# A change to a kernel

A Trainium2 kernel in raw Bass. Each change is traced through the code before it is run; then its result is given, and at the end why.

## The inputs

From the reference program:

~~~python
D_MODEL = 1024
BATCH = 1
SEQ = 512
DEPTH = 1
DEC_BATCH = 1
DEC_SEQ = 1024
PAST_LEN = 128
HEAD_DIM = 64
N_HEADS = D_MODEL // HEAD_DIM
A_HEADS = N_HEADS // 2
A_KV_HEADS = 2
A_GROUP = A_HEADS // A_KV_HEADS
A_RADIUS = 128
B_HEADS = N_HEADS - A_HEADS
B_DILATIONS = ((128, 1), (512, 4), (2048, 16))
A_WIDTH = A_HEADS * HEAD_DIM
A_KV_WIDTH = A_KV_HEADS * HEAD_DIM
B_WIDTH = B_HEADS * HEAD_DIM
MIX_WIDTH = A_WIDTH + B_WIDTH
IN_WIDTH = A_WIDTH + 2 * A_KV_WIDTH + 3 * B_WIDTH
N_EXPERTS = 16
N_GROUPS = 4
EXPERTS_PER_GROUP = N_EXPERTS // N_GROUPS
TOP_K = 2
D_EXPERT = 256
D_SHARED = 256
DEEPNORM_ALPHA = (2 * DEPTH) ** 0.25
DEEPNORM_BETA = (8 * DEPTH) ** -0.25
LN_EPS = 1e-5
RMS_EPS = 1e-6
kernel_name = "hybrid_bidir_window_dilated_moe_encoder"
_drawn_inputs = setup_inputs
def setup_inputs(seed: int = 0) -> dict:
    key = jax.random.key(seed)
    ks = jax.random.split(key, 22)
    nrm = jax.random.normal
    f32 = jnp.float32
    col_scale = jnp.concatenate([
        jnp.ones((A_WIDTH + A_KV_WIDTH,), f32),
        jnp.full((A_KV_WIDTH,), DEEPNORM_BETA, f32),
        jnp.ones((2 * B_WIDTH,), f32),
        jnp.full((B_WIDTH,), DEEPNORM_BETA, f32)])
    return {
        "x_prompt": nrm(ks[0], (BATCH, SEQ, D_MODEL), f32),
        "x_sample": nrm(ks[1], (DEC_BATCH, DEC_SEQ, D_MODEL), f32),
        "w_in": nrm(ks[2], (DEPTH, D_MODEL, IN_WIDTH), f32) * D_MODEL ** -0.5 * col_scale,
        "sink_a": nrm(ks[3], (DEPTH, A_HEADS), f32),
        "norm_a": 1.0 + 0.02 * nrm(ks[4], (DEPTH, A_WIDTH), f32),
        "norm_b": 1.0 + 0.02 * nrm(ks[5], (DEPTH, B_WIDTH), f32),
        "w_out": nrm(ks[6], (DEPTH, MIX_WIDTH, D_MODEL), f32) * MIX_WIDTH ** -0.5 * DEEPNORM_BETA,
        "ln1_g": 1.0 + 0.02 * nrm(ks[7], (DEPTH, D_MODEL), f32),
        "ln1_b": 0.02 * nrm(ks[8], (DEPTH, D_MODEL), f32),
        "w_router": nrm(ks[9], (D_MODEL, N_EXPERTS), f32) * D_MODEL ** -0.5,
        "router_bias": 0.01 * nrm(ks[10], (N_EXPERTS,), f32),
        "w_gate": nrm(ks[11], (DEPTH, N_EXPERTS, D_MODEL, D_EXPERT), f32) * D_MODEL ** -0.5,
        "w_up": nrm(ks[12], (DEPTH, N_EXPERTS, D_MODEL, D_EXPERT), f32) * D_MODEL ** -0.5,
        "w_down": nrm(ks[13], (DEPTH, N_EXPERTS, D_EXPERT, D_MODEL), f32) * D_EXPERT ** -0.5 * DEEPNORM_BETA,
        "ws_gate": nrm(ks[14], (DEPTH, D_MODEL, D_SHARED), f32) * D_MODEL ** -0.5,
        "ws_up": nrm(ks[15], (DEPTH, D_MODEL, D_SHARED), f32) * D_MODEL ** -0.5,
        "ws_down": nrm(ks[16], (DEPTH, D_SHARED, D_MODEL), f32) * D_SHARED ** -0.5 * DEEPNORM_BETA,
        "ln2_g": 1.0 + 0.02 * nrm(ks[17], (DEPTH, D_MODEL), f32),
        "ln2_b": 0.02 * nrm(ks[18], (DEPTH, D_MODEL), f32),
    }
def setup_inputs(seed=0):
    import zlib
    import numpy as np
    out = dict(_drawn_inputs(seed))
    spreads = {}
    factors = {}
    for name, (base, spread) in spreads.items():
        noise = np.random.default_rng([zlib.crc32(name.encode()), seed]).standard_normal(out[name].shape)
        drawn = base * np.exp(spread * noise) if base else spread * noise
        out[name] = __import__('jax').numpy.asarray(drawn.astype(out[name].dtype))
    for name, factor in factors.items():
        out[name] = (out[name] * factor).astype(out[name].dtype)
    return out
~~~

## The kernel

This version passes the check below. Parts that the changes do not touch are left out, as marked.

~~~python
import numpy as np
import concourse.bass as bass
from concourse import mybir
from contextlib import ExitStack
FP32 = mybir.dt.float32
FP32R = mybir.dt.float32r
I32 = mybir.dt.int32
U32 = mybir.dt.uint32
ALU = mybir.AluOpType
ACT = mybir.ActivationFunctionType
AX = mybir.AxisListType
P = 128
D = 1024
KD = D // P
SEQS = ((0, 512), (512, 1024))
TOKENS = 1536
TILES = TOKENS // P
HD = 64
PAIRS = 4
OW = HD + 2
NE = 16
NGRP = 4
DE = 256
# ... lines 24 to 33 left out
SLOT_TILES = (2 * TOKENS + NE * (RT - 1)) // RT // 2 * 2 + 2
# ... lines 35 to 37 left out
COLS = SLOT_TILES * 2
THIRD = 2 * TILES // 3
# ... lines 40 to 42 left out
GT = 512
# ... lines 44 to 57 stand in the diff
    slopes = np.exp2(-8.0 * h / 16).astype(np.float32)
    p = np.arange(P)[:, None]
    hd8 = np.float32(8.0)
    def table(step, ok, slope, mult=None):
# ... lines 62 to 75 left out
    row = np.zeros((P, 512), np.float32)
# ... lines 77 to 84 left out
def encoder_layer(nc, x, w_in, sink, norm_a, norm_b, w_out, ln1_g, ln1_b, w_router, router_bias,
                  w_gate, w_up, w_down, ws_gate, ws_up, ws_down, ln2_g, ln2_b,
                  tab_a, tab_1, tab_2, const, out):
    vb_d = nc.dram_tensor("vb_scratch", (TOKENS, 512), FP32, kind="Internal").ap()
    vb1_d = nc.dram_tensor("vb1_scratch", (TOKENS, 512), FP32, kind="Internal").ap()
# ... lines 90 to 95 stand in the diff
            return ctx.enter_context(nc.sbuf_tensor(name, list(shape), I32))
        def cut(tensor):
            at = [0]
            def take(*dims):
                n = int(np.prod(dims))
                v = tensor[:, at[0]:at[0] + n]
                at[0] += n
                assert at[0] <= tensor.shape[1], (tensor.name, at[0])
                if len(dims) == 2:
                    v = v.rearrange("p (a b) -> p a b", b=dims[1])
                if len(dims) == 3:
                    v = v.rearrange("p (a b c) -> p a b c", b=dims[1], c=dims[2])
                return v
            def move(word):
                at[0] = word
            return take, move
        keep = ctx.enter_context(nc.sbuf_tensor("keep", [P, 1089], FP32))
        take, _ = cut(keep)
# ... lines 114 to 121 left out
        gains = take(KD)
# ... lines 123 to 137 left out
        def split_pair(stack, name, words):
            return [stack.enter_context(nc.sbuf_tensor(name + part, [P, words], FP32R))
                    for part in ("_hi", "_lo")]
        def whole(t, w):
# ... lines 142 to 148 stand in the diff
            with ExitStack() as part:
                Q4_t = part.enter_context(nc.sbuf_tensor("Q4", [P, 2 * GT], FP32R))
# ... lines 151 to 156 left out
            with ExitStack() as part:
                wv_hi, wv_lo = split_pair(part, "w_v", KD * 640)
                a_work = part.enter_context(nc.sbuf_tensor("a_work", [P, 3 * D + KD * 640], FP32))
                take, _ = cut(a_work)
# ... lines 161 to 166 stand in the diff
            tB_t = phase.enter_context(nc.sbuf_tensor("tB", [P, 2 * 256 + 2 * 384], FP32))
            Q0_t = phase.enter_context(nc.sbuf_tensor("Q0", [P, 4 * GT], FP32R))
            KB_t = phase.enter_context(nc.sbuf_tensor("KB", [P, 2 * TOKENS], FP32R))
            Q1_t = phase.enter_context(nc.sbuf_tensor("Q1", [P, 4 * GT], FP32R))
            KA, KB = (t[:].rearrange("p (h n) -> p h n", h=2) for t in (KA_t, KB_t))
# ... lines 172 to 176 left out
            b_work = phase.enter_context(nc.sbuf_tensor("b_work", [P, 7088], FP32))
# ... lines 178 to 181 left out
            probT = take(2, 384)
# ... lines 183 to 205 stand in the diff
            mR = take(2, 8)
# ... lines 207 to 241 stand in the diff
            cmp_ = take(TILES, NE)
# ... lines 243 to 264 left out
            spare = take(COLS)
            steps = take(STEPS)
# ... lines 267 to 281 stand in the diff
        zjunk = take(D)
# ... lines 283 to 287 left out
        bank = [ctx.enter_context(nc.psum_tensor(f"bank{b}", [P, 512], FP32)) for b in range(8)]
# ... lines 289 to 295 stand in the diff
            lg_made lg_ready lgexp_done
# ... lines 297 to 301 left out
        S = {n: ctx.enter_context(nc.semaphore(n)) for n in names}
# ... lines 303 to 347 left out
        BLOCKS = [(0, g) for g in range(3)] + [(k, g) for g in range(3) for k in (1, 2)]
# ... lines 349 to 361 left out
        HEAD = [(0, 0, 8, 0, 4), (2, 0, 3, 5, 7), (1, 0, 8, 8, 12), (2, 3, 8, 13, 18)]
        PLAN = proj_plan(HEAD + [(3, 0, 8, 19, 23), (4, 0, 8, 24, 29), (5, 0, 8, 31, 40), (6, 0, 8, 41, 51), (7, 0, 8, 52, 61),
                                 (8, 0, 8, 62, 71)])
        PLAN_LAST = proj_plan(HEAD + [(3, 0, 8, 19, 22), (4, 0, 8, 23, 28), (5, 0, 8, 30, 46)])
# ... lines 366 to 389 left out
        def _(sp):
# ... lines 391 to 447 left out
            def dup(n, what, g, slot, keys):
                wait("proj_ready", n + 1)
                cols = slice(GT * g, GT * g + GT)
                for half in range(2):
                    rows = slice(HD * half, HD * half + HD)
                    for part in range(2):
# ... lines 454 to 457 left out
                        else:
# ... lines 459 to 464 stand in the diff
                sp.dma_start(rbias, router_bias.partition_broadcast(P)).then_inc(S["wr_loaded"], 16)
                for c in range(2):
                    sp.dma_start(nsink[:, c:8:2], sink[4 * c:4 * c + 4].partition_broadcast(P),
                                 allow_slow_non_contiguous=True).then_inc(S["wr_loaded"], 16)
# ... lines 469 to 489 stand in the diff
            sp.dma_start(tA, tab_a[0]).then_inc(S["ta_loaded"], 16)
# ... lines 491 to 509 left out
            def pair(i, last):
# ... lines 511 to 522 left out
                wait("qk_made", i * UNITS + 16)
# ... lines 524 to 534 stand in the diff
                    sp.dma_start(tA, tab_a[i + 1]).then_inc(S["ta_loaded"], 16)
                dup_pair(3, i)
# ... lines 537 to 550 stand in the diff
# ... lines 551 to 554 left out
# ... lines 555 to 567 stand in the diff
                store_o(7, i)
                if not last:
# ... lines 570 to 572 left out
# ... lines 573 to 581 stand in the diff
                store_o(8, i)
            od_ld, xr_ld = (S["od_ld0"], S["od_ld1"]), (S["xr_ld0"], S["xr_ld1"])
            for i in range(PAIRS):
# ... lines 585 to 591 stand in the diff
                    sp.dma_start(raw_gu[:, k, f], w.rearrange("(k p) f -> p k f", p=P)[:, k, :])\
                      .then_inc(S["wg_ld1" if half else "wg_ld0"], 16)
            def load_raw_d(w):
                sp.dma_start(raw_d, w.rearrange("(k p) n -> p k n", p=P)).then_inc(S["wd_ld"], 16)
            def c_step(t, s, ok):
                if ok(2) and not (isinstance(t, int) and t < 2):
# ... lines 598 to 617 stand in the diff
# ... lines 618 to 620 left out
            for q in range(EARLY):
                for h in range(2):
# ... lines 623 to 633 stand in the diff
# ... lines 634 to 638 left out
            sp.wait_ge(S["wg_lo"], KD)
# ... lines 640 to 684 left out
        def _(pe):
# ... lines 686 to 690 left out
            def three(o, w_hi, w_lo, x_hi, x_lo, first, last):
                nc.tensor.matmul(o, w_hi, x_hi, start=first, stop=False)
                nc.tensor.matmul(o, w_hi, x_lo, start=False, stop=False)
                return nc.tensor.matmul(o, w_lo, x_hi, start=False, stop=last)
# ... lines 695 to 786 left out
            def proj_steps(g, i, last):
                for n, k in (PLAN_LAST if last else PLAN).get(g, []):
                    if k == 0:
                        pe.wait_ge(S["proj_ready"], GROUPS * i + (PRE + (1 if n == 1 else 0 if n == 2 else n - 1)))
                        if n in (1, 6, 7):
                            pe.wait_ge(S["wq_lo"], i * 6 + (8, 10, 12)[(1, 6, 7).index(n)])
                    what, group, slot = PROJ[n]
# ... lines 794 to 829 stand in the diff
# ... lines 830 to 877 left out
            def rt(t, first=False):
# ... lines 879 to 881 left out
                for k in range(KD):
                    last = nc.tensor.matmul(bank[4][:, 0:NE], x1T[:, k, :], w_rt[:, k, :],
# ... lines 884 to 905 stand in the diff
                    c_step(2 * i + 4 + s, s, lambda d: True, 4)
# ... lines 907 to 1026 left out
        def _(act):
# ... lines 1028 to 1049 left out
            def w_split(n, w):
                act.wait_ge(S["wraw_ld"], n * 32 + 32)
# ... lines 1052 to 1057 stand in the diff
                act.wait_ge(S[f"wv_ld{k}"], 32)
                copy(wv_hi[:, 640 * k:640 * k + 640], raw_v[:, k, :]).then_inc(S["wv_hi"], 1)
            for t in range(TILES):
# ... lines 1061 to 1063 left out
                if t == 4:
# ... lines 1065 to 1070 stand in the diff
            for n in range(PRE - 1):
                if n in (1, 2, 3):
                    act.wait_ge(S["dup_done"], 64 * n)
                if n == 4:
                    act.wait_ge(S["dup_q"], 128)
# ... lines 1076 to 1092 left out
            def results(q, i):
# ... lines 1094 to 1107 stand in the diff
                    if g == (0 if i else 2):
                        act.wait_ge(S["dup_done"], 64 * (i * 3 + (4 if i else 3)))
                        act.wait_ge(S["dup_q"], 128 * (i * 6 + (1 if i else 2)))
# ... lines 1111 to 1115 left out
                    if g in splits(last):
                        m = splits(last)[g]
# ... lines 1118 to 1133 stand in the diff
            def merge_exp(t):
                act.wait_ge(S["merge_need"], t + 1)
                nc.scalar.activation(mD, mD, ACT.Exp).then_inc(S["merge_exp"], 1)
            def squares(t, s, junk=bank[7][:]):
                act.wait_ge(S["merged"], t + 1)
# ... lines 1139 to 1153 left out
            def high(dst, at, step, banks, sem, rows=P):
                view = dst[:].rearrange("p (k c) -> p k c", c=step)[:, at // step:at // step + KD,
# ... lines 1156 to 1164 stand in the diff
            def x1t(t, banks=bank[2:4]):
                act.wait_ge(S["x1T_made"], t + 1)
                two_banks(x1T, banks, S["x1T_ready"])
            def store_x1(t, s):
                act.wait_ge(S["x1_ready"], t + 1)
                act.dma_start(x1_t[t], x1s[:, s, :]).then_inc(S["x1_st1" if s else "x1_st0"], 16)
            def xg_high(q, half, n, banks=bank[2:4]):
                act.wait_ge(S["xgT_made"], 2 * q + half + 1)
# ... lines 1173 to 1186 stand in the diff
                if ok(-1) and ok(0):
                    store_x1(t - 1, 1 - s)
            def gu_high(n_k, k, w):
                nc.scalar.activation(w[0][:, bass.ds(k * 512, 512)], raw_gu.rearrange("p k f -> p (k f)")
                                     [:, bass.ds(k * 512, 512)], ACT.Copy).then_inc(S["wg_hi"], 1)
            x1_t = x1_d.rearrange("(t p) d -> t p d", p=P)
            exps(0, 0, False)
            exps(1, 0, False)
# ... lines 1195 to 1207 stand in the diff
                    c_step(2 * i + 4 + s, s, lambda d: True)
# ... lines 1209 to 1331 left out
        def _(dve):
# ... lines 1333 to 1351 left out
            def proj_low(n, b, mod4):
# ... lines 1353 to 1355 left out
                V.tensor_tensor(lo, sums, plain(hi), ALU.subtract).then_inc(S["proj_ready"], 1)
            xt(0)
            xt(1)
            for k in range(KD):
# ... lines 1360 to 1370 stand in the diff
                    w_split(2, w_k)
            def bias(u, i, last):
                kind, half, q_hi, q_lo, k, n, tab, v = kinds[u]
                if u in (0, 24, 32):
                    dve.wait_ge(S[("ta_loaded", "t1_loaded", "t2_loaded")[kind]], i * 16 + 16)
# ... lines 1376 to 1383 left out
            def pT(u, i):
# ... lines 1385 to 1388 left out
                else:
                    for c, (r, _) in enumerate(v):
# ... lines 1391 to 1401 stand in the diff
                    if (at := unit_at(g + 2, i, last)) is not None:
# ... lines 1403 to 1407 left out
                    for n in range(LAST_GROUPS if last else GROUPS - 1):
                        if end[n] == g - 1:
                            proj_low(GROUPS * i + (PRE + n), (PROJ_BANK_LAST if last else PROJ_BANK)[n], PROJ[n][0] == "k")
# ... lines 1411 to 1420 stand in the diff
                                dve.wait_ge(S["wr_loaded"], 64)
# ... lines 1422 to 1429 left out
            def low(dst, hi, at, step, banks, sem, rows=P):
                dv, hv = (a[:].rearrange("p (k c) -> p k c", c=step)[:, at // step:at // step + KD,
                                                                   at % step:at % step + rows]
                          for a in (dst, hi))
                for c in range(2):
                    last = V.tensor_tensor(dv[:, 4 * c:4 * c + 4, :],
# ... lines 1436 to 1444 stand in the diff
                dve.wait_ge(xr_ld[s], n)
                for c in range(2):
                    last = V.scalar_tensor_tensor(res[:, 512 * c:512 * c + 512], xr[:, s, 512 * c:512 * c + 512],
                                                  ALPHA, banks[c][:], ALU.mult, ALU.add)
                last.then_inc(S["res_done"], 1)
            def ln1_stats(t, s):
                dve.drain()
                for c in range(2):
                    V.bn_stats(bst[:, c, :], res[:, 512 * c:512 * c + 512])
                dve.drain()
                V.bn_aggr(mv[:, s, :], bst.rearrange("p a b -> p (a b)")).then_inc(S["ln_var"], 1)
            def ln1_apply(t, s, n):
                dve.wait_ge(S["ln_rstd"], t + 1)
                if n is not None:
                    dve.wait_ge(x1_st[s], n)
                    dve.wait_ge(S["x1T_made"], t - 1)
                V.scalar_tensor_tensor(res, res, mv[:, s, 0:1], ln1g, ALU.subtract, ALU.mult)
                dve.drain()
                V.scalar_tensor_tensor(x1s[:, s, :], res, rstd[:, s, :], ln1b, ALU.mult, ALU.add)\
                 .then_inc(S["x1_ready"], 1)
# ... lines 1465 to 1487 left out
            def merge_rows(t, s, parts=(0, 1, 2)):
# ... lines 1489 to 1495 left out
                if 2 in parts:
# ... lines 1497 to 1499 left out
                    V.tensor_tensor(om_of(t, s)[:, 512:1024], om_of(t, s)[:, 512:1024], junk2, ALU.add).then_inc(S["merged"], 1)
            def xg_low(q, half, n, banks=bank[2:4]):
                dve.wait_ge(S["xg_hi"], 2 * q + half + 1)
                hi, lo = xg_of(n)
# ... lines 1504 to 1519 stand in the diff
                    ln1_stats(t - 1, 1 - s)
                    ln1_apply(t - 1, 1 - s, None if isinstance(t, int) and t < 3 else (m + s - 1) * 16)
            bias(0, 0, False)
            bias(1, 0, False)
# ... lines 1524 to 1530 stand in the diff
                    c_step(2 * i + 4 + s, s, i + 2, lambda d: True)
# ... lines 1532 to 1801 left out
        def _(pool):
# ... lines 1803 to 1807 left out
            def c_step(t, s, ok, k=None):
                if ok(2):
                    pool.wait_ge(S["squares"], t + 3)
                    rsqrt(rms[:, s, :], ssq[:, s, :], eps_rms).then_inc(S["rms_rstd"], 1)
                if ok(-1):
                    pool.wait_ge(S["ln_var"], t)
                    rsqrt(rstd[:, 1 - s, :], mv[:, 1 - s, 1:2], eps_ln).then_inc(S["ln_rstd"], 1)
                if k is not None:
                    pool.wait_ge(S["wg_hi"], k + 1)
                    w = bass.ds(k * 512, 512)
                    G.tensor_tensor(gu1[1][:, w], raw_gu.rearrange("p k f -> p (k f)")[:, w],
                                    plain(gu1[0][:, w]), ALU.subtract).then_inc(S["wg_lo"], 1)
# ... lines 1820 to 1831 left out
                    end.then_inc(S["q_placed"], 1)
# ... lines 1833 to 1841 stand in the diff
                    c_step(2 * i + 4 + s, s, lambda d: True, 2 * i + 2 + s)
# ... lines 1843 to 1929 left out
~~~

## The check

Each version is built for the chip and then run in the instruction-level simulator with its race detector on. The run must end, and the outputs must be finite and agree with the reference within bounds. A version can fail by a data race, a semaphore race, a deadlock, NaN or inf, wrong values, a read of memory that it has not written, or a refusal by the build. The simulator fills memory that was never written with NaN and refuses most reads of bytes that still belong to an earlier tile.

## Change 1, to the kernel above

~~~diff
--- before.py
+++ after.py
@@ -44,14 +44,16 @@
 PRE = 6
 GROUPS = 9
 LAST_GROUPS = 6
-WO_UNITS = (36, 37, 38, 39, 40, 41, 42, 43, 50, 51, 52, 53, 54, 55, 56, 57)
-MERGES = (46, 57, 62)
-OT_UNIT = 55
-OP_UNIT = 58
-OP_UNITS = 14
-WARM = range(35, 55)
-WARM_BANK = 6
-OT0 = 10752
+WO_LOADS = (14, 16, 18, 20, 31, 33, 35, 37)
+MERGES = (46, 51, 56, 61)
+SQUARES = (51, 56, 61, 66)
+SCALED = (53, 58, 67, 70)
+OT_UNITS = (55, 67)
+OP_PLAN = {58 + n // 2: tuple((0, m) for m in (n, n + 1)) for n in range(0, 16, 2)}
+OP_PLAN.update({69 + n // 2: tuple((1, m) for m in (n, n + 1)) for n in range(0, 6, 2)})
+OP_REST = 6
+RES_UNIT = 66
+EARLY_OP = 2
 BIG = 3.0e38
 def constants():
     h = np.arange(1, 17, dtype=np.float32)
@@ -90,6 +92,7 @@
     o_d = nc.dram_tensor("o_scratch", (TOKENS, 3 * PAIRS * 2 * OW), FP32, kind="Internal").ap()
     x1_d = nc.dram_tensor("x1_scratch", (TOKENS, D), FP32, kind="Internal").ap()
     acc_d = nc.dram_tensor("acc_scratch", (TOKENS + 2 * P, D), FP32, kind="Internal").ap()
+    wo_d = nc.dram_tensor("wo_scratch", (P, 2 * KD * D), FP32, kind="Internal").ap()
     ctx = ExitStack()
     with ctx:
         def isb(name, *shape):
@@ -142,7 +145,7 @@
             return t[:].rearrange("p (k c) -> p k c", c=w)
         def plain(a):
             return a.bitcast(FP32)
-        RAW = 2 * D + KD * D
+        GU = KD * 2 * DE
         with ExitStack() as phase:
             xT_t = phase.enter_context(nc.sbuf_tensor("xT", [P, 2 * KD * TOKENS], FP32R))
             xT = xT_t[:].rearrange("p (g s k n) -> p g s k n", g=3, s=2, k=KD)
@@ -161,6 +164,10 @@
                 xin = take(2, D)
                 vst = take(2, 512)
                 raw_v = take(KD, 640)
+                take, move = cut(a_work)
+                move(3 * D)
+                wo_raw = [take(D) for _ in range(2)]
+                wo_s = [take(D) for _ in range(2)]
             KA_t = phase.enter_context(nc.sbuf_tensor("KA", [P, 2 * TOKENS], FP32R))
             tA_t = phase.enter_context(nc.sbuf_tensor("tA", [P, 2 * 384], FP32))
             stage = split_pair(phase, "stage", GT)
@@ -183,23 +190,19 @@
             ost = [take(4, 2, OW) for _ in range(3)]
             zeros = take(256)
         with ExitStack() as phase:
-            raw_o_t = phase.enter_context(nc.sbuf_tensor("raw_o", [P, KD * D], FP32))
-            raw_o = raw_o_t[:].rearrange("p (k n) -> p k n", n=D)
             w_o_t = phase.enter_context(nc.sbuf_tensor("w_o", [P, 2 * KD * D], FP32R))
             w_o = w_o_t[:].rearrange("p (k s n) -> p k s n", s=2, n=D)
-            ln1_t = phase.enter_context(nc.sbuf_tensor("ln1", [P, 2 * D], FP32))
-            ln1g, ln1b = ln1_t[:, 0:D], ln1_t[:, D:2 * D]
-            with ExitStack() as part:
-                part.enter_context(nc.sbuf_tensor("oT0_space", [P, OT0], FP32))
-                oT0_hi, oT0_lo = split_pair(part, "oT0", D)
-            c_work = phase.enter_context(nc.sbuf_tensor("c_work", [P, 12288], FP32))
-            take, _ = cut(c_work)
+            oT_hi, oT_lo = split_pair(phase, "oT", 2 * D)
+            xr_t = phase.enter_context(nc.sbuf_tensor("xr", [P, 2 * D], FP32))
+            xr = xr_t[:].rearrange("p (s n) -> p s n", s=2)
+            phase.enter_context(nc.sbuf_tensor("raw_d_space", [P, 2 * D], FP32))
+            phase.enter_context(nc.sbuf_tensor("Q4_space", [P, 2 * GT], FP32))
+            c_work = phase.enter_context(nc.sbuf_tensor("c_work", [P, 13824], FP32))
+            take, move = cut(c_work)
             x1s = take(2, D)
             res = take(D)
             x1T_flat = take(D)
             x1T = x1T_flat.rearrange("p (k c) -> p k c", c=P)
-            odt, om = [take(3 * PAIRS * 2 * OW)], [take(D)]
-            junk2 = take(512)
             mD = take(4, 8)
             mM = take(2, 8)
             mL = take(3, 8)
@@ -207,35 +210,40 @@
             mW = take(3, 8)
             ssq = take(2, 2)
             rms = take(2, 2)
-            odt.append(take(3 * PAIRS * 2 * OW))
-            xr = take(2, D)
-            om.append(take(D))
             bst = take(2, 6)
             mv = take(2, 2)
             rstd = take(2, 1)
-            oT_hi, oT_lo = split_pair(phase, "oT", 2 * D)
+            odt, om = [take(3 * PAIRS * 2 * OW)], [take(D)]
+            junk2 = take(512)
+            odt.append(take(3 * PAIRS * 2 * OW))
+            move(9472)
+            om.append(take(D))
+            move(11776)
+            ln1g, ln1b = take(D), take(D)
             def om_of(t, s):
                 return x1T_flat if isinstance(t, int) and t == 1 else om[s]
-        GU = KD * 2 * DE
         with ExitStack() as phase:
-            phase.enter_context(nc.sbuf_tensor("xg2_space", [P, RAW + 8 * D], FP32))
+            phase.enter_context(nc.sbuf_tensor("xg2_space", [P, 8 * D], FP32))
             xg2 = split_pair(phase, "xgT2", KD * 2 * P)
-        d_work = ctx.enter_context(nc.sbuf_tensor("d_work", [P, RAW + TILES * D], FP32))
+        d_work = ctx.enter_context(nc.sbuf_tensor("d_work", [P, (TILES + 4) * D], FP32))
         take, _ = cut(d_work)
-        slab = take(2, D)
-        raw_gu = take(KD, 2 * DE)
-        raw_d = take(2, D)
+        base = take(TILES, D)
+        xg = take(2, D)
         sg = take(2, 512)
         hx = take(2, 512)
-        base = take(TILES, D)
+        h_hi, h_lo = split_pair(ctx, "hT", 2 * 512)
+        slab = ctx.enter_context(nc.sbuf_tensor("slab", [P, 2, D], FP32))
+        wd_hi = ctx.enter_context(nc.sbuf_tensor("w_dn_hi", [P, 2 * D], FP32R))
+        raw_d_t = ctx.enter_context(nc.sbuf_tensor("raw_d", [P, 2 * D], FP32))
+        raw_d = raw_d_t[:].rearrange("p (k n) -> p k n", n=D)
         with ExitStack() as phase:
-            r_work = phase.enter_context(nc.sbuf_tensor(
-                "r_work", [P, 2 * GU - 2 * THIRD * (P + 3 * COLS) - 2 * TILES], FP32))
             oneA_t = phase.enter_context(nc.sbuf_tensor("oneA", [P, 2 * THIRD * P], FP32R))
             oneB_t = phase.enter_context(nc.sbuf_tensor("oneB", [P, 2 * THIRD * 3 * COLS], FP32R))
             gate_t = phase.enter_context(nc.sbuf_tensor("gate_hi", [P, 2 * TILES], FP32R))
             oneA = oneA_t[:].rearrange("p (b c a) -> p b c a", b=2, a=P)
             oneB = oneB_t[:].rearrange("p (b c v s) -> p b c v s", b=2, v=3, s=COLS)
+            r_work = phase.enter_context(nc.sbuf_tensor(
+                "r_work", [P, 2 * GU - 2 * THIRD * (P + 3 * COLS) - 2 * TILES], FP32))
             take, _ = cut(r_work)
             score = take(TILES, NE)
             rank = take(TILES, NE)
@@ -267,15 +275,16 @@
             free_row = cmp_.rearrange("p t e -> p (t e)")[:, 0:COLS]
         gu0 = split_pair(ctx, "w_gu0", GU)
         xg1 = split_pair(ctx, "xgT", KD * 2 * P)
-        wd_hi, wd_lo = split_pair(ctx, "w_dn", 2 * D)
-        h_hi, h_lo = split_pair(ctx, "hT", 2 * 512)
-        xg = ctx.enter_context(nc.sbuf_tensor("xg", [P, 2, D], FP32))
+        wd_lo = ctx.enter_context(nc.sbuf_tensor("w_dn_lo", [P, 2 * D], FP32R))
+        ctx.enter_context(nc.sbuf_tensor("spare", [P, 512], FP32))
+        raw_gu_t = ctx.enter_context(nc.sbuf_tensor("raw_gu", [P, GU], FP32))
+        raw_gu = raw_gu_t[:].rearrange("p (k f) -> p k f", f=2 * DE)
+        rows0 = raw_gu_t[:, 0:2 * D].rearrange("p (h d) -> p h d", d=D)
         with ExitStack() as phase:
             xg3 = split_pair(phase, "xgT3", KD * 2 * P)
         gu1 = split_pair(ctx, "w_gu1", GU)
         w_gu = (gu0, gu1)
-        take, move = cut(d_work)
-        move(2048)
+        take, _ = cut(raw_gu_t)
         ln2g = take(D)
         ln2b = take(D)
         zb = take(D)
@@ -289,7 +298,7 @@
         names = """id_loaded c_loaded x_ld0 x_ld1 xt_made xts_ready
             v_made v_ready vb_st0 vb_st1 proj_made proj_hi proj_ready dup_done dup_q ta_loaded t1_loaded t2_loaded
             v1_loaded v2_loaded qk_made biased exp_done pT_made pT_ready pv_made o_ready q_placed steps_begun steps_late zeros_ready y_zeroed
-            o_st0 o_st1 o_st2 wo_loaded wo_rest wr_loaded ln1_loaded
+            o_st0 o_st1 o_st2 gains_ld wo_ld0 wo_ld1 wo_st wo_back0 wo_back1 wr_loaded ln1_loaded
             wv_ld0 wv_ld1 wv_ld2 wv_ld3 wv_ld4 wv_ld5 wv_ld6 wv_ld7 wv_hi wv_made xs_hi wraw_ld wq_hi wq_lo wo_hi wo_lo
             od_ld0 od_ld1 xr_ld0 xr_ld1 x1_st0 x1_st1 op_made res_done oT_made oT_hi oT_lo om_ready
             merge_need merge_exp merged squares rms_rstd ln_var ln_rstd x1_ready x1T_made x1T_ready
@@ -459,6 +468,20 @@
                             for other in range(2):
                                 sp.dma_start(plain(Q[slot][HD * other:HD * other + HD, half, part, :]), src)\
                                   .then_inc(S["dup_q"], 16)
+            def load_wo(k):
+                if k == 0:
+                    sp.wait_ge(S["wv_made"], KD)
+                if k > 1:
+                    sp.wait_ge(S["wo_lo"], 2 * k - 2)
+                for c in range(2):
+                    row = 256 * c + HD * k if k < 4 else P * k + HD * c
+                    sp.dma_start(wo_raw[k % 2][HD * c:HD * c + HD, :], w_out[row:row + HD])\
+                      .then_inc(S["wo_ld1" if k % 2 else "wo_ld0"], 16)
+            def store_wo(k):
+                sp.wait_ge(S["wo_lo"], 2 * k + 2)
+                for part in range(2):
+                    sp.dma_start(wo_d[:, (2 * k + part) * D:(2 * k + part + 1) * D], wo_s[part])\
+                      .then_inc(S["wo_st"], 16)
             def load_small():
                 sp.dma_start(cst[:, P:512], const[:, P:512]).then_inc(S["c_loaded"], 16)
                 sp.dma_start(w_rt, w_router.rearrange("(k p) e -> p k e", p=P)).then_inc(S["wr_loaded"], 16)
@@ -469,21 +492,31 @@
                 for c in range(2):
                     sp.dma_start(gains[HD * c:HD * c + HD, 0:4],
                                  norm_a[256 * c:256 * c + 256].rearrange("(i p) -> p i", p=HD),
-                                 allow_slow_non_contiguous=True).then_inc(S["wo_loaded"], 16)
+                                 allow_slow_non_contiguous=True).then_inc(S["gains_ld"], 16)
                 sp.dma_start(gains[:, 4:8], norm_b.rearrange("(k p) -> p k", p=P),
-                             allow_slow_non_contiguous=True).then_inc(S["wo_loaded"], 16)
+                             allow_slow_non_contiguous=True).then_inc(S["gains_ld"], 16)
             load_x(2)
             load_x(3)
             load_w(KA0, KA0 + HD)
             for t in range(4, TILES):
                 store_v(t - 4)
                 load_x(t)
+                if t == 4:
+                    load_small()
+                if t >= 7:
+                    store_wo(t - 7)
+                if t >= 5:
+                    load_wo(t - 5)
                 if t == 8:
                     load_qa(0, 1)
-                if t == 9:
-                    load_small()
             for t in range(TILES - 4, TILES):
                 store_v(t)
+                if t == TILES - 4:
+                    store_wo(5)
+                    load_wo(7)
+                if t == TILES - 3:
+                    store_wo(6)
+            store_wo(7)
             load_kb(0, 2)
             for s in range(2):
                 sp.wait_ge(vb_st[s], 48 * (TILES // 2) + 16)
@@ -524,11 +557,6 @@
                 dup_pair(1, i)
                 store_o(1, i)
                 dup_pair(2, i)
-                if last:
-                    sp.wait_ge(S["proj_made"], PRE + GROUPS * i + 2)
-                    for c, part in enumerate((w_out[0:256], w_out[256:512])):
-                        sp.dma_start(raw_o[HD * c:HD * c + HD, 0:4, :],
-                                     part.rearrange("(i p) n -> p i n", p=HD)).then_inc(S["wo_loaded"], 16)
                 store_o(2, i)
                 if not last:
                     wait("biased", i * UNITS + 24)
@@ -537,14 +565,15 @@
                 wait("qk_made", i * UNITS + 24)
                 if last:
                     dup_pair(4, i)
-                    sp.dma_start(raw_o[:, 4:8, :], w_out[512:1024].rearrange("(k p) n -> p k n", p=P))\
-                      .then_inc(S["wo_rest"], 16)
                     store_o(3, i)
                     store_o(4, i)
                     sp.wait_ge(o_st[0], 16 * 11 + 16)
                     sp.wait_ge(o_st[1], 16 * 11 + 16)
-                    sp.dma_start(odt[0], od_t[0]).then_inc(od_ld[0], 16)
+                    for t in range(2):
+                        sp.dma_start(odt[t], od_t[t]).then_inc(od_ld[t], 16)
                     dup_pair(5, i)
+                    for t in range(2):
+                        sp.dma_start(xr[:, t, :], x_t[t]).then_inc(xr_ld[t], 16)
                 else:
                     dup_pair(4, i)
                     store_o(3, i)
@@ -555,13 +584,14 @@
                     store_o(4, i)
                 store_o(5, i)
                 if last:
-                    sp.wait_ge(S["dup_q"], 128 * 6 * PAIRS)
-                    sp.dma_start(odt[1], od_t[1]).then_inc(od_ld[1], 16)
                     sp.wait_ge(S["merged"], 1)
                     sp.dma_start(odt[0], od_t[2]).then_inc(od_ld[0], 16)
                 if not last:
                     dup_pair(6, i)
                 store_o(6, i)
+                if last:
+                    sp.wait_ge(S["merged"], 2)
+                    sp.dma_start(odt[1], od_t[3]).then_inc(od_ld[1], 16)
                 if not last:
                     wait("qk_made", i * UNITS + 56)
                     dup_pair(7, i)
@@ -573,9 +603,6 @@
                     sp.dma_start(t1, tab_1[i + 1]).then_inc(S["t1_loaded"], 16)
                     sp.dma_start(t2, tab_2[i + 1]).then_inc(S["t2_loaded"], 16)
                 if last:
-                    sp.wait_ge(S["merged"], 2)
-                    sp.dma_start(odt[1], od_t[3]).then_inc(od_ld[1], 16)
-                if last:
                     wait("qk_made", i * UNITS + 68)
                     sp.dma_start(ln1g, ln1_g.partition_broadcast(P)).then_inc(S["ln1_loaded"], 16)
                     sp.dma_start(ln1b, ln1_b.partition_broadcast(P)).then_inc(S["ln1_loaded"], 16)
@@ -585,7 +612,6 @@
                 pair(i, i == PAIRS - 1)
             wait("o_ready", 18 * PAIRS)
             sp.wait_ge(S["pT_ready"], UNITS * PAIRS)
-            sp.dma_start(xr[:, 0, :], x_t[0]).then_inc(xr_ld[0], 16)
             def load_raw_gu(gate_w, up_w, half):
                 k = slice(KD // 2 * half, KD // 2 * half + KD // 2)
                 for w, f in ((gate_w, slice(0, DE)), (up_w, slice(DE, 2 * DE))):
@@ -598,20 +624,14 @@
                     sp.wait_ge(S["merged"], t + 1)
                     sp.dma_start(odt[s], od_t[t + 2]).then_inc(od_ld[s], 16)
                 if ok(1):
-                    if not isinstance(t, int) or t > 0:
-                        sp.wait_ge(S["res_done"], t)
-                    else:
-                        sp.wait_ge(S["op_made"], 1)
+                    sp.wait_ge(S["res_done"], t)
                     sp.dma_start(xr[:, 1 - s, :], x_t[t + 1]).then_inc(xr_ld[1 - s], 16)
-            for t in range(2):
-                c_step(t, t, lambda d: True)
-                if t == 0:
-                    sp.wait_ge(S["wo_lo"], 2 * KD)
-                    for c in range(3):
-                        sp.wait_ge(o_st[c], 16 * 3 * PAIRS + 16)
-                    for half in range(2):
-                        load_raw_gu(ws_gate, ws_up, half)
-                    load_raw_d(ws_down)
+            for c in range(3):
+                sp.wait_ge(o_st[c], 16 * 3 * PAIRS + 16)
+            for half in range(2):
+                load_raw_gu(ws_gate, ws_up, half)
+            load_raw_d(ws_down)
+            c_step(1, 1, lambda d: True)
             with sp.Fori(0, TILES // 2 - 2) as i:
                 for s in range(2):
                     c_step(2 * i + 2 + s, s, lambda d: True)
@@ -623,11 +643,13 @@
                     sp.wait_ge(S[f"x1_st{h}"], 16 * (q + 1))
                 if q == 1:
                     sp.wait_ge(S["op_made"], TILES)
-                    sp.dma_start(xg[:], x1_two[q]).then_inc(S["rows1_ld"], 16)
+                    sp.dma_start(xg, x1_two[q]).then_inc(S["rows1_ld"], 16)
                     continue
                 if q > 1:
                     sp.wait_ge(S["xgT_made"], 2)
-                sp.dma_start(slab, x1_two[q]).then_inc(S["rows_ld"], 16)
+                if q == 0:
+                    sp.wait_ge(S["wg_lo"], KD)
+                sp.dma_start(slab[:] if q else rows0, x1_two[q]).then_inc(S["rows_ld"], 16)
             for q in range(EARLY):
                 sp.dma_start(base[:, 2 * q:2 * q + 2, :], x1_two[q]).then_inc(S["base_ld"], 16)
             for h in range(2):
@@ -794,36 +816,33 @@
                     proj(w_q if what == "q" else w_k, group, k, (PROJ_BANK_LAST if last else PROJ_BANK)[n])
             def ot(t, s, banks=bank[5:7]):
                 pe.wait_ge(S["om_ready"], t + 1)
-                if t > 2:
+                if isinstance(t, int) and t == 1:
+                    pe.wait_ge(S["res_done"], 1)
+                if not isinstance(t, int) or t > 3:
                     pe.wait_ge(S["oT_lo"], t)
                 transposes(om_of(t, s), banks, S["oT_made"])
-            def op_first(n):
+            def op_early(t, n):
                 k, c = n % KD, n // KD
                 if n == 0:
-                    pe.wait_ge(S["oT_lo"], 1)
-                if c == 0:
-                    pe.wait_ge(S["wo_lo"], 2 * k + 2)
-                last = three(bank[6 + c][:], oT0_hi[:, k * P:k * P + P], oT0_lo[:, k * P:k * P + P],
+                    pe.wait_ge(S["oT_lo"], t + 1)
+                if t == 0 and n in (0, 4):
+                    pe.wait_ge(S["wo_back1" if n else "wo_back0"], 64)
+                a = t * D + k * P
+                last = three(bank[6 + c][:], oT_hi[:, a:a + P], oT_lo[:, a:a + P],
                              w_o[:, k, 0, 512 * c:512 * c + 512], w_o[:, k, 1, 512 * c:512 * c + 512],
                              k == 0, k == KD - 1)
                 if n == 2 * KD - 1:
                     last.then_inc(S["op_made"], 1)
-            def warm(i, count):
-                pe.wait_ge(S["proj_ready"], GROUPS * i + PRE + 5)
-                for c in range(count):
-                    nc.tensor.matmul(bank[WARM_BANK][:], KB[:, 0, 0:P], KB[:, c, 0:GT], start=True, stop=True)
             def pair(i, last):
                 for g in range(UNITS):
                     if (at := unit_at(g + 2, i, last)) is not None:
                         qk(*at)
                     proj_steps(g, i, last)
-                    if last and g in WARM:
-                        warm(i, 1 if PLAN_LAST.get(g) else 2)
-                    if last and g == OT_UNIT:
+                    if last and g in OT_UNITS:
                         pe.wait_ge(S["proj_ready"], PRE + GROUPS * i + LAST_GROUPS)
-                        ot(0, 0, bank[6:8])
-                    if last and OP_UNIT <= g < OP_UNIT + OP_UNITS:
-                        op_first(g - OP_UNIT)
+                        ot(OT_UNITS.index(g), OT_UNITS.index(g), bank[6:8])
+                    for t, n in OP_PLAN.get(g, ()) if last else ():
+                        op_early(t, n)
                     if (at := unit_at(g + 1, i, last)) is not None:
                         pT(*at)
                     pv(g, i)
@@ -884,22 +903,25 @@
                                             start=k == 0, stop=k == KD - 1)
                 last.then_inc(S["lg_made"], 1)
             def c_step(t, s, ok, n):
-                op(t, s, n == 1, (lambda: dxt(slab, 1, 0, 0)) if n == TILES - 1 else None)
+                op(t, s, n == EARLY_OP, (lambda: dxt(rows0, 1, 0, 0)) if n == TILES - 1 else None)
                 if ok(-2):
+                    if n == EARLY_OP:
+                        pe.wait_ge(S["oT_lo"], 4)
                     x1t(t - 2, s, n == 2)
                 if ok(2):
-                    if n == 1:
-                        pe.wait_ge(S["res_done"], 1)
+                    if n == EARLY_OP:
+                        pe.wait_ge(S["res_done"], 2)
                     ot(t + 2, s)
                 if n == TILES - 2:
-                    dxt(slab, 0, 0, 0)
+                    dxt(rows0, 0, 0, 0)
                 if ok(-3):
                     rt(t - 3, n == 3)
-            ot(1, 1, bank[2:4])
-            for n in range(OP_UNITS, 2 * KD):
-                op_first(n)
-            ot(2, 0, bank[4:6])
-            for t in range(1, 4):
+            for n in range(OP_REST, 2 * KD):
+                if n == 3 * KD // 2:
+                    ot(2, 0, bank[4:6])
+                op_early(1, n)
+            ot(3, 1, bank[2:4])
+            for t in range(EARLY_OP, 4):
                 c_step(t, t % 2, lambda d, t=t: 0 <= t + d < TILES, t)
             with pe.Fori(0, TILES // 2 - 3) as i:
                 for s in range(2):
@@ -1052,6 +1074,16 @@
                 for c in range(2):
                     copy(w[0][:, 512 * c:512 * c + 512], raw_w_t[:, 512 * c:512 * c + 512])\
                       .then_inc(S["wq_hi"], 1)
+            def wo_high(k):
+                if k == 0:
+                    act.wait_ge(S["gains_ld"], 48)
+                act.wait_ge(S["wo_ld1" if k % 2 else "wo_ld0"], 32 * (k // 2) + 32)
+                if k > 0:
+                    act.wait_ge(S["wo_st"], 32 * k)
+                for c in range(2):
+                    w = slice(512 * c, 512 * c + 512)
+                    nc.scalar.activation(wo_s[0][:, w].bitcast(FP32R), wo_raw[k % 2][:, w], ACT.Copy,
+                                         scale=gains[:, k:k + 1]).then_inc(S["wo_hi"], 1)
             xt(0)
             xt(1)
             for k in range(KD):
@@ -1065,6 +1097,8 @@
                     w_split(0, w_k)
                 if t == 9:
                     w_split(1, w_q)
+                if t >= 4:
+                    wo_high(t - 4)
             def proj_high(n, b, mod4):
                 act.wait_ge(S["proj_made"], n + 1)
                 copy(*by_place(stage[0][:], bank[b][:], mod4)).then_inc(S["proj_hi"], 1)
@@ -1094,14 +1128,11 @@
                 act.wait_ge(S["pv_made"], i * 18 + q + 1)
                 copy(ost[q // 2 % 3][:, :, q % 2, 0:HD],
                      bank[4 + q % 2][:, 0:4 * HD].rearrange("p (t e) -> p t e", e=HD)).then_inc(S["o_ready"], 1)
-            def wo_high(n):
-                k, w = n // 2, slice(512 * (n % 2), 512 * (n % 2) + 512)
-                if n == 0:
-                    act.wait_ge(S["wo_loaded"], 80)
-                if n == KD:
-                    act.wait_ge(S["wo_rest"], 16)
-                nc.scalar.activation(w_o[:, k, 0, w], raw_o[:, k, w], ACT.Copy, scale=gains[:, k:k + 1])\
-                  .then_inc(S["wo_hi"], 1)
+            def wo_back(k):
+                if k == 0:
+                    act.wait_ge(S["wo_st"], 32 * KD)
+                at = slice(2 * k * D, 2 * k * D + 2 * D)
+                act.dma_start(plain(w_o_t[:, at]), wo_d[:, at]).then_inc(S["wo_back1" if k >= 4 else "wo_back0"], 16)
             def pair(i, last):
                 end = group_end(PLAN_LAST if last else PLAN)
                 for g in range(UNITS):
@@ -1118,16 +1149,17 @@
                         w_split(3 * i + (3 + m), (w_q, w_k, w_q)[m])
                     if (at := unit_at(g + 2, i, last)) is not None:
                         exps(*at)
-                    if last and g in WO_UNITS:
-                        wo_high(WO_UNITS.index(g))
-                    if last and g == OT_UNIT + 1:
-                        oT_high(0, 0, bank[6:8], oT0_hi)
+                    if last and g in WO_LOADS:
+                        wo_back(WO_LOADS.index(g))
+                    if last and g - 1 in OT_UNITS:
+                        t = OT_UNITS.index(g - 1)
+                        oT_high(t, t, bank[6:8])
                     for t, m in enumerate(MERGES if last else ()):
                         if g == m + 1:
                             merge_exp(t)
-                        if g == m + 5:
+                        if g == SQUARES[t]:
                             squares(t, t % 2, x1s[:, 1, 0:512])
-                        if g == m + 7:
+                        if g == SCALED[t]:
                             scaled(t, t % 2)
                     if g % 4 == 3:
                         results(g // 4, i)
@@ -1156,9 +1188,9 @@
                                                                   at % step:at % step + rows]
                 copy(view[:, 0:4, :], banks[0][:].rearrange("p (k c) -> p k c", c=P)[:, :, 0:rows])
                 copy(view[:, 4:8, :], banks[1][:].rearrange("p (k c) -> p k c", c=P)[:, :, 0:rows]).then_inc(sem, 1)
-            def oT_high(t, s, banks=bank[5:7], hi=oT_hi):
+            def oT_high(t, s, banks=bank[5:7]):
                 act.wait_ge(S["oT_made"], t + 1)
-                high(hi, s * D, P, banks, S["oT_hi"])
+                high(oT_hi, s * D, P, banks, S["oT_hi"])
             def lg(t):
                 act.wait_ge(S["lg_made"], t + 1)
                 copy(logits[:, t, :], bank[4][:, 0:NE]).then_inc(S["lg_ready"], 1)
@@ -1173,14 +1205,14 @@
                 high(xg_of(n)[0], half * P, 2 * P, banks, S["xg_hi"], half_rows(n, half))
             def c_step(t, s, ok, n=4):
                 if ok(1):
-                    oT_high(t + 1, 1 - s, bank[2:4] if n == 0 else bank[4:6] if n == 1 else bank[5:7])
-                if ok(2) and n > 0:
+                    oT_high(t + 1, 1 - s, bank[2:4] if n == EARLY_OP else bank[5:7])
+                if ok(2):
                     merge_exp(t + 2)
                 if ok(-4):
                     lg(t - 4)
                 if ok(-3):
                     x1t(t - 3)
-                if ok(2) and n > 0:
+                if ok(2):
                     norm(t + 2, s)
                 if n == TILES - 1:
                     xg_high(0, 0, 0, bank[5:7])
@@ -1195,13 +1227,13 @@
             for i in range(PAIRS):
                 pair(i, i == PAIRS - 1)
             act.wait_ge(S["o_ready"], 18 * PAIRS)
-            for t in range(2):
-                c_step(t, t % 2, lambda d, t=t: 0 <= t + d < TILES, t)
+            oT_high(2, 0, bank[4:6])
+            store_x1(0, 0)
             act.wait_ge(S["wg_ld0"], 32)
             act.wait_ge(S["wg_ld1"], 32)
             act.wait_ge(S["y_zeroed"], 32)
-            for t in range(2, 4):
-                c_step(t, t % 2, lambda d, t=t: 0 <= t + d < TILES)
+            for t in range(EARLY_OP, 4):
+                c_step(t, t % 2, lambda d, t=t: 0 <= t + d < TILES, t)
                 gu_high(0, t - 2, gu1)
             with act.Fori(0, TILES // 2 - 3) as i:
                 for s in range(2):
@@ -1360,11 +1392,20 @@
                 dve.wait_ge(S["wv_hi"], k + 1)
                 V.tensor_tensor(wv_lo[:, 640 * k:640 * k + 640], raw_v[:, k, :],
                                 plain(wv_hi[:, 640 * k:640 * k + 640]), ALU.subtract).then_inc(S["wv_made"], 1)
+            def wo_low(k):
+                for c in range(2):
+                    w = slice(512 * c, 512 * c + 512)
+                    dve.wait_ge(S["wo_hi"], 2 * k + c + 1)
+                    V.scalar_tensor_tensor(wo_s[1][:, w].bitcast(FP32R), wo_raw[k % 2][:, w], gains[:, k:k + 1],
+                                           wo_s[0][:, w], ALU.mult, ALU.subtract).then_inc(S["wo_lo"], 1)
             for t in range(2, TILES):
                 xt(t)
                 if t == 6:
                     w_split(0, w_k)
+                if t >= 5:
+                    wo_low(t - 5)
             w_split(1, w_q)
+            wo_low(KD - 1)
             for n in range(PRE - 1):
                 proj_low(n, FIRST_BANK[n], False)
                 if n == 2:
@@ -1391,11 +1432,6 @@
                         last = V.tensor_copy(probT[0:r, u % 2, P * c:P * c + P],
                                              bank[2 + u % 2][0:r, P * c:P * c + P])
                 last.then_inc(S["pT_ready"], 1)
-            def wo_low(n):
-                k, w = n // 2, slice(512 * (n % 2), 512 * (n % 2) + 512)
-                dve.wait_ge(S["wo_hi"], n + 1)
-                V.scalar_tensor_tensor(w_o[:, k, 1, w], raw_o[:, k, w], gains[:, k:k + 1],
-                                       plain(w_o[:, k, 0, w]), ALU.mult, ALU.subtract).then_inc(S["wo_lo"], 1)
             def pair(i, last):
                 end = group_end(PLAN_LAST if last else PLAN)
                 for g in range(UNITS):
@@ -1411,10 +1447,13 @@
                     if g in splits(last):
                         m = splits(last)[g]
                         w_split(3 * i + (3 + m), (w_q, w_k, w_q)[m])
-                    if last and g in WO_UNITS:
-                        wo_low(WO_UNITS.index(g))
-                    if last and g == OT_UNIT + 1:
-                        oT_low(0, 0, bank[6:8], oT0_hi, oT0_lo)
+                    if last and g - 1 in OT_UNITS:
+                        t = OT_UNITS.index(g - 1)
+                        oT_low(t, t, bank[6:8])
+                    if last and g == RES_UNIT:
+                        residual(0, 0, 16, bank[6:8])
+                    if last and g == RES_UNIT + 1:
+                        ln1_stats(0, 0)
                     for t, m in enumerate(MERGES if last else ()):
                         if g == m:
                             if t == 0:
@@ -1436,9 +1475,9 @@
                                            banks[c][:].rearrange("p (k c) -> p k c", c=P)[:, :, 0:rows],
                                            plain(hv[:, 4 * c:4 * c + 4, :]), ALU.subtract)
                 last.then_inc(sem, 1)
-            def oT_low(t, s, banks=bank[5:7], hi=oT_hi, lo=oT_lo):
+            def oT_low(t, s, banks=bank[5:7]):
                 dve.wait_ge(S["oT_hi"], t + 1)
-                low(lo, hi, s * D, P, banks, S["oT_lo"])
+                low(oT_lo, oT_hi, s * D, P, banks, S["oT_lo"])
             def residual(t, s, n, banks=bank[0:2]):
                 dve.drain()
                 dve.wait_ge(S["op_made"], t + 1)
@@ -1504,16 +1543,14 @@
                 low(lo, hi, half * P, 2 * P, banks, S["xg_lo"], half_rows(n, half))
             def c_step(t, s, m, ok, n=4):
                 if ok(-1):
-                    residual(t - 1, 1 - s, (m + s) * 16, bank[6:8] if n == 1 else bank[0:2])
-                if ok(2) and n > 0:
+                    residual(t - 1, 1 - s, (m + s) * 16, bank[6:8] if n == EARLY_OP else bank[0:2])
+                if ok(2):
                     merge_max(t + 2, s, m * 16 + 32)
                 if ok(1):
-                    oT_low(t + 1, 1 - s, bank[2:4] if n == 0 else bank[4:6] if n == 1 else bank[5:7])
-                if ok(2) and n > 0:
+                    oT_low(t + 1, 1 - s, bank[2:4] if n == EARLY_OP else bank[5:7])
+                if ok(2):
                     merge_factors(t + 2, s)
                     merge_rows(t + 2, s)
-                if n == 0:
-                    dve.wait_ge(S["ln1_loaded"], 32)
                 if n == TILES - 1:
                     xg_low(0, 0, 0, bank[5:7])
                 if ok(-1):
@@ -1524,7 +1561,10 @@
             pT(0, 0)
             for i in range(PAIRS):
                 pair(i, i == PAIRS - 1)
-            for t in range(4):
+            oT_low(2, 0, bank[4:6])
+            dve.wait_ge(S["ln1_loaded"], 32)
+            ln1_apply(0, 0, None)
+            for t in range(EARLY_OP, 4):
                 c_step(t, t % 2, t // 2, lambda d, t=t: 0 <= t + d < TILES, t)
             with dve.Fori(0, TILES // 2 - 3) as i:
                 for s in range(2):
@@ -1833,9 +1873,10 @@
             for i in range(PAIRS):
                 for g in range(3):
                     if i == PAIRS - 1 and g == 2:
-                        c_step(-2, 0, lambda d: d == 2)
+                        for t in (-2, -1):
+                            c_step(t, t % 2, lambda d: d == 2)
                     place_queries(i, g, i == PAIRS - 1)
-            for t in range(-1, 4):
+            for t in range(4):
                 c_step(t, t % 2, lambda d, t=t: 0 <= t + d < TILES, t - 2 if t >= 2 else None)
             with pool.Fori(0, TILES // 2 - 3) as i:
                 for s in range(2):
~~~

### Trace

1. Hunks in order.
- Constants: `WO_UNITS`, `WARM`, `OT0` go. `WO_LOADS`, `SQUARES`, `SCALED`, `OP_PLAN`, `EARLY_OP` come.
- DRAM `wo_d`, 16384 words per partition.
- `wo_raw`, `wo_s`: four 1024-word views of `a_work` from word 3072.
- Output phase: `w_o` first, then `oT`, `xr`, spaces, and `c_work` re-cut. `raw_o` and `oT0` go.
- Expert phase: `slab`, `raw_d`, `xg`, `raw_gu`, `h`, `w_dn` move.
- Semaphores `gains_ld`, `wo_ld0/1`, `wo_st`, `wo_back0/1` are new.
- SP: `load_wo`, `store_wo`, earlier `load_small`, `odt` and `xr` loads moved, tail reordered.
- PE: early transposes at 55 and 67, `op_early` from 58, warm-up gone.
- ACT: `wo_high` into `wo_s`, `wo_back` DMAs, new merge units.
- DVE: `wo_low`, `residual(0)` at 66.
- Pool: two `c_step`s before the last `place_queries`.

2. Who frees the bytes under `wo_raw` and `wo_s`? `xin` is 2048 words, `vst` 1024, `raw_v` 5120, so the views cover 3072..7168, all in `raw_v`. `load_wo(0)` waits `wv_made >= 8`, whose increments follow DVE's last reads, themselves behind `wv_hi`. This closes.

3. Does the two-slot loop hold? `load_wo(2)` waits `wo_lo >= 2`, the lows of k=0. `load_wo(7)` waits 12, the lows of k=5. ACT waits `wo_ld` 32*(k//2)+32: 32 at k=0, 64 at k=2, 128 at k=7. The next load in a slot is issued only after that count was consumed. For `wo_s`, `wo_high(k)` waits `wo_st >= 32*k`: 32 at k=1, 224 at k=7. `store_wo(k)` itself waits `wo_lo >= 2k+2`, so later stores cannot fill an earlier count. Rows: k<4 takes 256c+64k, otherwise 128k+64c, the same split as the old `raw_o` loads. Scaling uses `gains`, guarded by three DMAs, 48.

4. Can the first phase lock? SP at t=7 stores k=0, needing DVE's t=5 work and ACT's t=4 work. ACT's k=0 needs `load_small` at SP t=4 and `load_wo(0)` at t=5. At the end ACT k=7 needs 224, met by `store_wo(6)`, which needs `wo_lo` 14 from DVE t=11. `wo_low(7)` follows, then `store_wo(7)`. No cycle appears.

5. Where do the four views lie relative to the following buffers? The part held `w_v` at 2*5120 and then `a_work`, so the views start 10240+3072 = 13312 words after the part's base. After it come `KA` 3072, `tA` 768, `stage` 1024, `tB` 1280, `Q0` 2048, `KB` 3072, `Q1` 2048: a sum of 13312. The next printed allocation is `b_work`, 7088 words. Lines 172 to 176 are left out. Without an allocation there, `wo_raw` is `b_work` 0..2048 and `wo_s` is `b_work` 2048..4096. The new `c_work` offsets fit this map: 9472 and 11776 differ by 2304 = 1024+1280, exactly `stage` to `Q0`.

6. Who waits for the last read of `wo_s`? `store_wo(7)` starts two DMAs reading `wo_s[0]` and `wo_s[1]`, bringing `wo_st` from 224 to 256. The semaphore name is new, so all its waits are in the diff. They are ACT's `32 * k`, at most 224, and `32 * KD` in `wo_back(0)`, reached only in the last pair at g=14. Every earlier use of `b_work` in pairs 0, 1 and 2 lacks it.

7. Could another wait cover it? SP next runs `load_kb(0, 2)` and waits on `vb_st`, raised by the value stores. The Trainium skill's DMA page says two DMAs on the same queue are not ordered in completion and that the dependent work must wait on the first DMA's semaphore. `vb_st` says nothing about `store_wo(7)`. `wo_lo >= 16` orders only what precedes the store. The scores, probabilities, V tiles and `ost` of `b_work` must be filled in pair 0; their exact cuts are partly left out, but 2048 words from 2048 lie within its 7088 and the named later fields (`probT` 768, `ost` 1584, `zeros` 256) total only 2608. A pair-0 write over bytes that the store still reads is likely unordered.

8. `wo_back`: k 0..3 fills words 0..8192 of `xT`, group 0; k 4..7 fills group 1, starting at unit 31 after projection 4 ends at 28. The first starts at 14 after projection 1 ends at 12; `PROJ` is left out, so the group of projection 2 cannot be confirmed. Matmuls wait `wo_back0` and `wo_back1` at 64, four DMAs each, which closes the DRAM-to-SBUF side, and `wo_st` 256 closes the DRAM write side.

9. Banks 6 and 7: `ot(0)` at 55, `op_early(0)` over 58..65 after `oT_lo` 1, `residual(0)` at 66 on `op_made` 1, `ot(1)` at 67 after `res_done` 1, `op_early(1)` from 69 after `oT_lo` 2, and `ot(4)` after `res_done` 2. These close. `x1t(0)` reuses banks 2 and 3 only after `oT_lo` 4. The waits that free banks 4 and 5 for `ot(2)` are not all printed.

10. Pool now waits `squares >= 2`, raised at unit 56, before `place_queries(3, 2)`. If PE needed that placement for unit 56, whose `qk` is at g=54, this would lock; if only for the block at 64, with `qk` at 62, it runs. The deciding lines 1820 to 1831 are left out, so this stays possible only.

11. `raw_gu` starts at 39424 words after the base of `d_work`, and SP loads it after all `o_ready`, `pT_ready` and `o_st`. `rows0` waits `wg_lo` 8. `xg` and `base` wait `op_made` 12. No fault shows.

12. The strongest finding is step 6: the final store's reads of `wo_s` have no completion wait on `wo_st` before their bytes return as `b_work` in pair 0. It precedes the possible lock of step 10. The forecast is a data race reported on those bytes, with the left-out allocation lines as the remaining doubt.

Verdict before the run: it fails with a data race (chance of passing: 33 in 100).

### Result

The version passed the check. It also gave the right result on a Trainium2 chip.

## Why change 1 passed

A near version failed with a data race:

~~~text
RaceCondition: Single-core race (core 0)
WRITE(oT_hi) without proper synchronization with prior op READ(oT_hi) which is PE instruction #3550, but this WRITE is only synchronized with PE instructions through #3548.
Prior Instruction I-5285 :  PE Matmult out=[dt.float32@bank7_set:[[512, 128], [1, 512]]] in=[dt.float32r@w_o_set+9728:[[16384, 128], [1, 512]], dt.float32r@oT_hi_set+1536:[[2048, 128], [1, 128]]] start_tensor_calc=False stop_tensor_calc=False tile_size=(128, 128) tile_position=(0, 0) 
[cut]
~~~

From that version to this one:

~~~diff
--- before.py
+++ after.py
@@ -920,6 +920,6 @@
                 if n == 3 * KD // 2:
                     ot(2, 0, bank[4:6])
-                    ot(3, 1, bank[2:4])
                 op_early(1, n)
+            ot(3, 1, bank[2:4])
             for t in range(EARLY_OP, 4):
                 c_step(t, t % 2, lambda d, t=t: 0 <= t + d < TILES, t)
~~~

The riskiest place is the reuse of `oT_hi` slot 1. `op_early(1, n)` reads words 1024 to 2047 (`a = t * D + k * P`), and `oT_high(3, 1, bank[2:4])` overwrites the same words. ACT waits only on `oT_made >= 4`, raised by `ot(3, 1, bank[2:4])`. For t = 3 `ot` has no `oT_lo` wait, so its position in PE's program is the guard. Here it follows the whole loop `for n in range(OP_REST, 2 * KD)`. The Trainium skill's TensorE page says matmuls complete in program order, so count 4 implies that n = 6 to 15 have been read.

In the near version `ot(3, ...)` sat at n = 12, before `op_early(1, 12)` to `op_early(1, 15)`. The message fits: `oT_hi_set+1536` is 1024 + 4 x 128, so k = 4; `bank7` is c = 1, so n = 12; `w_o_set+9728` is 8192 + 1024 + 512, so the matmul is the second of `three`, `w_hi` with `x_lo`, which also reads `oT_hi`. The write was synchronised only through #3548, the read is #3550. The message does not name the writer; it is likely `oT_high(3, 1, ...)`.

`ot(2, 0, bank[4:6])` may stay at n = 12: slot 0 was last read by `op_early(0, 15)` at unit 65.

The trace in hindsight. Steps 5 to 7 carried the forecast. Step 5 wrote "Without an allocation there": lines 172 to 176, which decide where `b_work` starts after `Q1`, are left out. Its start for `KA`, the base of the part holding `w_v`, does agree with the printed scopes, since that part closes before `KA_t`. The new `Q4_space` stands after the 24576 words that match `xT`, where `Q4` is printed, and does not say where `b_work` starts. The match of 2304 words fixes only a difference between two offsets, not where `b_work` starts. Step 7 then treated the overlap, and the first writer of it, as established. It is true that no printed wait on `wo_st` reaches 256 before `wo_back(0)`; whether a pair-0 write meets those bytes is not shown, and the pass is all that speaks on it in the simulator.

Step 9 checked banks for `ot(1)`, `ot(2)` and `ot(4)` but never asked who still reads slot 1 of `oT_hi` when `ot(3)` releases `oT_high(3, ...)`. The printed loop and the line after it answer that. Step 10's possible lock did not occur.

To carry over. When a consumer's overwrite of a two-slot buffer is released only by a later PE instruction's semaphore, check that this instruction is issued after the last matmul that reads the old slot. An overlap derived across unprinted allocations should not outweigh such a printed order.
